# A change to a kernel

A Trainium2 kernel in Tile. Each change is traced through the code before it is run; then its result is given, and at the end why.

## The inputs

From the reference program:

~~~python
D_MODEL = 1024
BATCH = 1
SEQ = 1024
DEPTH = 1
DEC_BATCH = 1
DEC_SEQ = 64
PAST_LEN = 256
CHUNK = 64
N_SB_HEADS = 8
SB_HEAD_DIM = D_MODEL // N_SB_HEADS
D_SB = N_SB_HEADS * SB_HEAD_DIM
SB_BLOCK = 128
N_SG_GROUPS = 4
D_SG = D_MODEL
SG_GROUP_DIM = D_SG // N_SG_GROUPS
SG_CHUNK = 128
N_MEM = 256
N_MEM_HEADS = 4
MEM_HEAD_DIM = D_MODEL // N_MEM_HEADS
D_MEMQ = N_MEM_HEADS * MEM_HEAD_DIM
N_BRANCH = 3
D_FF = -(-8 * D_MODEL // (3 * 256)) * 256
IN_SIZES = (D_SB, D_SB, D_SB, D_SG, D_SG, D_MEMQ)
D_IN = sum(IN_SIZES) + N_BRANCH * D_MODEL
EPS = 1e-6
kernel_name = "stickbreak_gmlp_memory_stream_encoder"
_first_inputs = setup_inputs
_narrow_inputs = setup_inputs
~~~

The reference program's inputs, by name, type and shape:

~~~text
x_prompt: float32 [1, 1024, 1024]
x_sample: float32 [1, 64, 1024]
cache_sb_k: float32 [1, 1, 256, 8, 128]
cache_sb_v: float32 [1, 1, 256, 8, 128]
cache_mem_k: float32 [1, 1, 256, 4, 256]
cache_mem_v: float32 [1, 1, 256, 4, 256]
mem_prompt: float32 [1, 256, 1024]
g_pre_mix: float32 [1, 1024]
w_in: float32 [1, 1024, 9216]
b_gate: float32 [1, 3072]
ln_sg_g: float32 [1, 1024]
ln_sg_b: float32 [1, 1024]
w_spatial: float32 [1, 4, 128, 128]
b_spatial: float32 [1, 4, 128]
g_mem: float32 [1, 1024]
w_mem_kv: float32 [1, 1024, 2048]
w_branch: float32 [1, 3, 1024, 1024]
w_out: float32 [1, 1024, 1024]
g_post_mix: float32 [1, 1024]
g_pre_ffn: float32 [1, 1024]
w_ffn_in: float32 [1, 1024, 5632]
w_ffn_out: float32 [1, 2816, 1024]
g_post_ffn: float32 [1, 1024]
~~~

## The kernel

This version passes the check below. Parts that the changes do not touch are left out, as marked.

~~~python
import math
from contextlib import ExitStack
import concourse.bass as bass
import concourse.tile as tile
from concourse import mybir
from concourse.masks import make_identity
from concourse._compat import with_exitstack
F32 = mybir.dt.float32
F32R = mybir.dt.float32r
AF = mybir.ActivationFunctionType
ALU = mybir.AluOpType
AX = mybir.AxisListType
P = 128
T = 1088
HT = 544
D = 1024
D_FF = 2816
EPS = 1e-6
NSLOT = 40
NSMALL = 11
SUBS = {"a": (0, 256), "b": (256, 288)}
FGROUPS = [6, 6, 5, 5]
SB_LAG = 3
OT = 24
SG_STEP = 6
N_SPLIT = 3
@with_exitstack
def encoder_layer(
    ctx: ExitStack,
    tc: tile.TileContext,
    x_prompt, x_sample, cache_sb_k, cache_sb_v, cache_mem_k, cache_mem_v, mem_prompt,
    g_pre_mix, w_in, b_gate, ln_sg_g, ln_sg_b, w_spatial, b_spatial, g_mem, w_mem_kv,
    w_branch, w_out, g_post_mix, g_pre_ffn, w_ffn_in, w_ffn_out, g_post_ffn,
    y_prompt, y_sample, sb_k_prompt, sb_v_prompt, mem_k_prompt, mem_v_prompt,
    sb_k_sample, sb_v_sample, sg_v_sample,
):
    nc = tc.nc
    ctx.enter_context(tc.manual_schedule())
    keep = ctx.enter_context(tc.tile_pool(name="keep", bufs=1))
    sm = ctx.enter_context(tc.tile_pool(name="sm", bufs=4))
    arena = ctx.enter_context(tc.tile_pool(name="arena", bufs=1))
    ps = ctx.enter_context(tc.tile_pool(name="ps", bufs=2, space=bass.MemoryType.PSUM))
    dram = ctx.enter_context(tc.tile_pool(name="dram", bufs=1, space=bass.MemoryType.DRAM))
    cnt = [0]
    def nm(s):
        cnt[0] += 1
        return f"{s}_{cnt[0]}"
    def A(shape, dt=F32, s="a"):
        return arena.tile(shape, dt, tag="s", name=nm(s), bufs=NSLOT)
    def U(shape, dt=F32, s="u"):
        return arena.tile(shape, dt, tag="u", name=nm(s), bufs=NSMALL)
    def PB():
        return ps.tile([P, 1024], F32, tag="b", name=nm("pb"), bufs=3)
    def PT():
        return ps.tile([P, 512], F32, tag="t", name=nm("pt"), bufs=2)
    def dtile(shape, s):
        return dram.tile(shape, F32, tag=s, name=s)
    def f32(ap):
        return ap.bitcast(F32)
    def f32r(ap):
        return ap.bitcast(F32R)
    def load(dst, src):
        nc.sync.dma_start(dst, src)
    def store(dst, src):
        nc.sync.dma_start(dst, src)
    def act(out, in_, f=AF.Copy, **kw):
        nc.scalar.activation(out, in_, f, **kw)
    def sub(out, a, b):
        nc.vector.tensor_tensor(out, a, b, op=ALU.subtract)
    def add(out, a, b):
        nc.vector.tensor_tensor(out, a, b, op=ALU.add)
    def mul(out, a, b):
        nc.vector.tensor_tensor(out, a, b, op=ALU.mult)
    def split(src, hi, lo):
        act(hi, src)
        sub(lo, src, f32(hi))
    def mm3(out, wh, wl, xh, xl, start, stop):
        nc.tensor.matmul(out, lhsT=wh, rhs=xh, start=start, stop=False)
        nc.tensor.matmul(out, lhsT=wh, rhs=xl, start=False, stop=False)
        nc.tensor.matmul(out, lhsT=wl, rhs=xh, start=False, stop=stop)
    def tp(out, in_):
        nc.tensor.transpose(out, in_, ident)
    ident = keep.tile([P, P], F32, tag="ident", name="ident")
    make_identity(nc, ident)
    mhalf = keep.tile([P, 1], F32, tag="mhalf", name="mhalf")
    nc.vector.memset(mhalf, -0.5)
    cols = keep.tile([P, 64], F32, tag="cols", name="cols")
    zero = keep.tile([P, P], F32, tag="zero", name="zero")
    nc.gpsimd.memset(zero, 0.0)
    c_gmem, c_gpre, c_gffn, c_lng, c_lnb = [cols[:, 8 * i:8 * i + 8] for i in range(5)]
    c_gate = cols[:, 40:64]
    memk = [dtile([P, 1024], f"memk{h}") for h in range(4)]
    memv = [dtile([P, 1024], f"memv{h}") for h in range(4)]
    mqT = [[dtile([P, T], f"mqT{r}{p}") for p in "hl"] for r in range(8)]
    qT = [[dtile([P, T], f"qT{r}{p}") for p in "hl"] for r in range(8)]
    kT = [[dtile([P, T], f"kT{r}{p}") for p in "hl"] for r in range(8)]
    vS = [[dtile([P, 1024], f"vS{r}{p}") for p in "hl"] for r in range(8)]
    v8S = [dtile([64, P], f"v8S{r}") for r in range(8)]
    uT = [dtile([P, T], f"uT{r}") for r in range(8)]
    vgS = dtile([9, P, D], "vgS")
    gsc = [dtile([P, T], f"gsc{r}") for r in range(24)]
    osc = [dtile([8, P, T], f"osc{i}") for i in range(3)]
    x2sc = [dtile([P, D], f"x2sc{t}") for t in range(9)]
    actS = [dtile([P, T], f"actS{f}") for f in range(22)]
    now = [0]
    due = []
    bg = []
    def later(n, fn):
        due.append((now[0] + n, fn))
    def tick(n=1):
        now[0] += 1
        i = 0
        while i < len(due):
            if due[i][0] <= now[0]:
                due.pop(i)[1]()
            else:
                i += 1
        while n > 0 and bg:
            try:
                next(bg[0])
                n -= 1
            except StopIteration:
                bg.pop(0)
    def drain():
        while bg or due:
            tick()
    raws, wops, steps = [], [], []
    raw_t, wop_t = {}, {}
    nraw, nwop = [0], [0]
    RA = [2]
    LA = [2]
    def get_raw(i):
        while nraw[0] <= min(i + RA[0], len(raws) - 1):
            raw_t[nraw[0]] = raws[nraw[0]]()
            nraw[0] += 1
        return raw_t[i]
    def get_wop(i):
        while nwop[0] <= min(i + LA[0], len(wops) - 1):
            wop_t[nwop[0]] = wops[nwop[0]]()
            nwop[0] += 1
        return wop_t[i]
    pos = [0]
    def run(n, bgn=1):
        for _ in range(n):
            ws, fn = steps[pos[0]]
            pos[0] += 1
            tiles = [get_wop(w) for w in ws]
            fn(tiles)
            for w in ws:
                wop_t.pop(w, None)
            tick(bgn)
    def raw_load(srcs, nk):
        def f():
            r = A([P, nk, 256], F32, "raw")
            w = 256 // len(srcs)
            for i, s in enumerate(srcs):
                load(r[:, :, i * w:(i + 1) * w], s.rearrange("(k p) m -> p k m", p=P))
            return r
        raws.append(f)
        return len(raws) - 1
    def wsplit(src, nk=4):
        t = A([P, 2, nk, P], F32R, "whl")
        split(src, t[:, 0], t[:, 1])
        return t
    X = {}
    def x_alloc(name, s):
        n = SUBS[s][1]
        X[name, s] = (A([P, 4, n], F32R, f"Xh{name}{s}"), A([P, 4, n], F32R, f"Xl{name}{s}"))
    PCOL = {"a": (256, 512), "b": (512, 800), "ab": (256, 800)}
    TCOL = {"a": (0, 256), "b": (256, 544), "ab": (0, 544)}
    def strassen_unit(halves, subs, consume):
        r0 = raw_load(halves[0], 4)
        r1 = raw_load(halves[1], 4)
        st = {}
        lo_, hi_ = TCOL[subs]
        pl, ph = PCOL[subs]
        def blk(i):
            r = get_raw(r0 if i in ("11", "21") else r1)
            return r[:, :, :P] if i[0] == "1" else r[:, :, P:]
# ... lines 180 to 197 left out
        def product(w, xname, post):
            wi = mk(w)
            def f(tiles):
                wt = tiles[0]
                pt = PB()
                for s in subs:
                    c0, c1 = PCOL[s]
                    xh, xl = X[xname, s]
                    for k in range(4):
                        mm3(pt[:, c0:c1], wt[:, 0, k, :], wt[:, 1, k, :], xh[:, k, :], xl[:, k, :], k == 0, k == 3)
                post(pt[:, pl:ph])
            steps.append(([wi], f))
        def C(m, t):
            c = st["c"][m]
            return c[:, t * HT:(t + 1) * HT] if subs == "ab" else c[:, t, :]
        def u():
            return U([P, HT])[:, lo_:hi_]
        def p1(pt):
            st["t1"] = u()
            act(st["t1"], pt)
        def p2(pt):
            if subs == "ab":
                st["c"] = [A([P, T], F32, "c") for _ in range(2)]
            else:
                st["c"] = [(U if subs == "a" else A)([P, 2, hi_ - lo_], F32, "c") for _ in range(2)]
            add(C(0, 0), pt, st["t1"])
        def p6(pt):
            st["U2"] = u()
            add(st["U2"], pt, st["t1"])
        def p7(pt):
            st["U3"] = u()
            add(st["U3"], pt, st["U2"])
        def p5(pt):
            add(C(1, 1), pt, st["U3"])
            st["U4"] = u()
            add(st["U4"], pt, st["U2"])
        def p3(pt):
            add(C(0, 1), pt, st["U4"])
        def p4(pt):
            add(C(1, 0), pt, st["U3"])
            consume(subs, st["c"])
        product("A11", "B11", p1)
# ... lines 240 to 245 left out
    CHUNKS = [(0, "a"), (0, "b"), (1, "a"), (1, "b")]
    def xchunk(k, t, s):
        xh, xl = X[f"B{k // 4 + 1}{t + 1}", s]
        return xh[:, k % 4, :], xl[:, k % 4, :]
    def conv_pair(parts, xf, halves, evac, post=None):
        rs = [raw_load(srcs, nk) for srcs, nk in parts]
        def mk(i, m):
            nk = parts[i][1]
            def f():
                return wsplit(get_raw(rs[i])[:, :, m * P:(m + 1) * P], nk)
            wops.append(f)
            return len(wops) - 1
        for m in range(2):
            ws = [mk(i, m) for i in range(len(parts))]
            K = sum(nk for _, nk in parts)
            def f(tiles, m=m, K=K):
                for hi, chunks in enumerate(halves):
                    pt = PB()
                    for (t, s, out) in chunks:
                        k = 0
                        for i, (_, nk) in enumerate(parts):
                            for kk in range(nk):
                                xh, xl = xf(k, t, s)
                                mm3(out(pt), tiles[i][:, 0, kk, :], tiles[i][:, 1, kk, :], xh, xl,
                                    k == 0, k == K - 1)
                                k += 1
                    evac(m, hi, pt)
                    if post:
                        post(m, hi)
                    if hi < len(halves) - 1:
                        tick()
            steps.append((ws, f))
    def cols_of(a, b):
        return lambda pt: pt[:, a:b]
    HALVES = [[(t, "a", cols_of(256, 512)), (t, "b", cols_of(512, 800))] for t in range(2)]
    def tile_rows(i):
        if i < 8:
            return [((i % 2) * HT + (i // 2) * P, P)]
        return [(512, 32), (HT + 512, 32)]
    def segs(i, prompt, sample):
        r = 0
        for t0, n in tile_rows(i):
            a = t0
            while a < t0 + n:
                e = min(t0 + n, 1024) if a < 1024 else t0 + n
                src = prompt[a:e, :] if a < 1024 else sample[a - 1024:e - 1024, :]
                yield src, r, e - a
                r += e - a
                a = e
    def nrows(i):
        return P if i < 8 else 64
    def load_tile(i, prompt, sample, s="xt"):
        t = A([P, D], F32, s)
        if i == 8:
            nc.gpsimd.memset(t[64:, :], 0.0)
        for src, r, n in segs(i, prompt, sample):
            load(t[r:r + n, :], src)
        return t
    def pipeline(seqs):
        n = max(a + len(st) for a, st in seqs)
        for t in range(n):
            for a, st in seqs:
                if 0 <= t - a < len(st):
                    st[t - a]()
            yield
    def rstd_of(ss, n):
        r = sm.tile([P, 1], F32, tag="rstd", name=nm("rstd"))
        nc.vector.tensor_scalar(r, ss, 1.0 / n, EPS, op0=ALU.mult, op1=ALU.add)
        nc.gpsimd.tensor_tensor(r, r, mhalf, op=ALU.pow)
        return r
    def rms_stages(x, out, dve=True):
        d = {}
        def sq():
            ss = sm.tile([P, 1], F32, tag="ss1", name=nm("ss1"))
            xx, oo = x(), out()
            act(A([P, D], F32, "junk") if oo is xx else oo, xx, AF.Square, accum_out=ss)
            d["r"] = rstd_of(ss, D)
        def sc():
            nc.vector.tensor_scalar(out(), x(), d["r"], None, op0=ALU.mult)
        return [sq, sc]
    def tr8(src):
        pt = PB().rearrange("p (k q) -> p k q", k=8)
        for k in range(8):
            tp(pt[:, k, :], src[:, k * P:(k + 1) * P])
        return pt
    def psub(out, a, b):
        nc.gpsimd.tensor_tensor(out, a, b, op=ALU.subtract)
    def form_stages(j, get, gcol):
        s = "a" if j < 2 else "b"
        c = (j % 2) * P if j < 4 else 256
        n = P if j < 4 else 32
        d = {}
        g = gcol.unsqueeze(2).to_broadcast([P, 8, n])
        def put(name, src):
            hi, lo = X[name, s]
            split(src, hi[:, :, c:c + n], lo[:, :, c:c + n])
        def f0():
            if s not in XA:
                XA.add(s)
                for n_ in XN:
                    x_alloc(n_, s)
            b0 = d["b0"] = (A if n == P else U)([P, 8, n], F32, "bt0")
            if j < 4:
                mul(b0, tr8(get(2 * j)), g)
            else:
                p = tr8(get(8))
                b1 = d["b1"] = U([P, 8, n], F32, "bt1")
                mul(b0, p[:, :, :32], g)
                mul(b1, p[:, :, 32:64], g)
        def f1():
            if j < 4:
                b1 = d["b1"] = A([P, 8, n], F32, "bt1")
                mul(b1, tr8(get(2 * j + 1)), g)
            put("B11", d["b0"][:, :4])
        def f2():
            b0, b1 = d["b0"], d["b1"]
            d["v"] = b0[:, :4], b0[:, 4:], b1[:, :4], b1[:, 4:]
            b11, b21, b12, b22 = d["v"]
            psub(b11, b12, b11)
            put("B21", b21)
            put("B22", b22)
        def f3():
            b11, b21, b12, b22 = d["v"]
            psub(b12, b22, b12)
            sub(b22, b22, b11)
            put("T1", b11)
        def f4():
            b11, b21, b12, b22 = d["v"]
            put("T3", b12)
            sub(b21, b21, b22)
            put("T2", b22)
        def f5():
            put("T4", d["v"][1])
        return [f0, f1, f2, f3, f4, f5]
    XA = set()
    XN = ["B11", "B21", "T2", "T3", "T1", "B22", "T4"]
    MH = {}
    def memkv_pair(h, kv):
        col = kv * D + h * 256
        parts = [([w_mem_kv[0, kh * 512:(kh + 1) * 512, col:col + 256]], 4) for kh in range(2)]
        st = {}
        def evac(m, hi, pt):
            if m == 0:
                st["t"] = U([P, 2, 256], F32, "mkT")
            act(st["t"][:, m, :], pt[:, :256])
            if m == 1:
                later(1, fin)
        def fin():
            t = st["t"]
            pt = PT().rearrange("p (m d) -> p m d", m=2)
            for m in range(2):
                for dt in range(2):
# ... lines 398 to 403 left out
            def put():
                store(dst[0, 0, :, h, :].rearrange("(m p) d -> p m d", p=P), o)
                store((memv if kv else memk)[h], f32(hl).rearrange("p s m d -> p (s m d)"))
# ... lines 407 to 413 left out
    def win_halves(col):
        return [[w_in[0, kh * 512:(kh + 1) * 512, col:col + 256]] for kh in range(2)]
    def rows_out(dst, f=None):
        def g(p):
            def consume(subs, c):
                for m in range(2):
                    if f is not None:
                        act(c[m], c[m], f)
                def put():
                    for m in range(2):
                        store(dst[2 * p + m], c[m])
                later(2, put)
            return consume
        return g
    def split_out(dst, c):
        hi = A([P, T], F32R, "rowh")
        act(hi, c)
        sub(c, c, f32(hi))
        def put():
            store(dst[0], f32(hi))
            store(dst[1], c)
        later(2, put)
    def q_out(dst):
        def g(p):
            def consume(subs, c):
                for m in range(2):
                    later(m, lambda m=m: split_out(dst[2 * p + m], c[m]))
            return consume
        return g
    def gates_out(p):
        def consume(subs, c):
            for m in range(2):
                r = 2 * p + m
                act(c[m], c[m], AF.Sigmoid, bias=c_gate[:, r:r + 1])
            def put():
                for m in range(2):
                    store(gsc[2 * p + m], c[m])
            later(2, put)
        return consume
# ... lines 453 to 455 left out
            def g():
                pt = PT()
                blocks = [0, 1, 2, 3] if q == 0 else [4, 5, 6, 7] if q == 1 else [8]
                for i, b in enumerate(blocks):
                    a = b * P if b < 8 else T - P
                    tp(pt[:, i * P:(i + 1) * P], c[:, a:a + P])
                if q < 2:
                    act(o[:, 4 * q:4 * q + 4, :], pt.rearrange("p (i d) -> p i d", i=4))
                else:
                    act(o[64:, 8, :], pt[64:, :P])
                    later(1, lambda: fin(o))
# ... lines 467 to 469 left out
    def tm_store(dst_p, dst_s, h, o):
        store(dst_p[0, 0, :, h, :].rearrange("(j p) d -> p j d", p=P), o[:, :8, :])
        store(dst_s[0, 0, :, h, :], o[64:, 8, :])
    def k_out(p):
        def consume(subs, c):
            for m in range(2):
                h = 2 * p + m
                def fin(o, h=h, m=m):
                    tm_store(sb_k_prompt, sb_k_sample, h, o)
                    later(m, lambda: split_out(kT[h], c[m]))
                transposed(c[m], fin)
        return consume
# ... lines 482 to 485 left out
                def fin(o, h=h):
                    tm_store(sb_v_prompt, sb_v_sample, h, o)
                    store(v8S[h], o[64:, 8, :])
                    hi, lo = A([P, 1024], F32R, "vrh"), A([P, 1024], F32, "vrl")
                    ov = o[:, :8, :].rearrange("p j d -> p (j d)")
                    act(hi, ov)
                    sub(lo, ov, f32(hi))
                    def put():
                        store(vS[h][0], f32(hi))
                        store(vS[h][1], lo)
                    later(2, put)
                transposed(c[m], fin)
        return consume
    def vg_out(p):
        def consume(subs, c):
            for m in range(2):
                ct = 2 * p + m
                act(c[m], c[m], AF.Gelu_apprx_tanh)
                def fin(o, ct=ct):
                    store(vgS[:8, :, ct * P:(ct + 1) * P].rearrange("t p d -> p t d"), o[:, :8, :])
                    store(vgS[8, :64, ct * P:(ct + 1) * P], o[64:, 8, :])
                transposed(c[m], fin)
        return consume
    COL = {n: i * D for i, n in enumerate(["q", "k", "v", "u", "sv", "mq", "g"])}
# ... lines 510 to 514 left out
    BR = [2, 1, 0]
    M = {}
    def load_o(b, t, s):
        o0, n = SUBS[s]
        a = t * HT + o0
        for kh in range(2):
            r = A([P, 4, n], F32, "oraw")
            load(r, osc[b][kh * 4:kh * 4 + 4, :, a:a + n].rearrange("k p n -> p k n"))
            name = f"B{kh + 1}{t + 1}"
            x_alloc(name, s)
            split(r, *X[name, s])
    XR = {}
    def merged_to_x(t):
        a = t * HT
        for s in "ab":
            o0, n = SUBS[s]
            for k2 in range(4):
                if t == 0:
                    XR[s, k2] = (A([P, 2, 2, n], F32R, "Xrh"), A([P, 2, 2, n], F32R, "Xrl"))
                hi, lo = XR[s, k2]
                for k in range(2):
                    split(M["acc"][2 * k2 + k][:, a + o0:a + o0 + n], hi[:, k, t, :], lo[:, k, t, :])
    GROUPS = [(0, 256, [0, 1]), (384, 160, [3, 4]), (256, 128, [2])]
    def halves_of(row, g):
        c, n, _ = GROUPS[g]
        return row.rearrange("p (t n) -> p t n", t=2)[:, :, c:c + n]
    def group_out(pt, g):
        n = GROUPS[g][1]
        return pt[:, :2 * n].rearrange("p (t n) -> p t n", t=2)
    def branch_pair(bi, b, p):
        parts = [([w_branch[0, b, kh * 512:(kh + 1) * 512, p * 256:p * 256 + 256]], 4) for kh in range(2)]
        def evac(m, t, pt):
            c = 2 * p + m
            src = pt[:, 256:800]
            if t == 0:
                g = M["g"] = A([P, T], F32, "grow")
                load(g, gsc[b * 8 + c])
                if bi == 0:
                    M["acc"][c] = A([P, T], F32, "acc")
            dst = M["acc"][c][:, t * HT:(t + 1) * HT]
            g = M["g"][:, t * HT:(t + 1) * HT]
            if bi == 0:
                mul(dst, src, g)
            else:
                mul(g, src, g)
                add(dst, dst, g)
        def post(m, t):
            if p == 3 and m == 1:
                if bi < 2:
                    for s in "ab":
                        load_o(BR[bi + 1], t, s)
                else:
                    merged_to_x(t)
        conv_pair(parts, xchunk, HALVES, evac, post)
    M["acc"] = {}
    for bi, b in enumerate(BR):
        for p in range(4):
            branch_pair(bi, b, p)
    n_branch = len(steps) - n_mem - n_win
    def post_stages(i, get_yT, gpost, res_load, d):
        def ld():
            d["x"] = res_load()
        def tr():
            get = get_yT()
            pt = d["pt"] = PB()
            for m in range(8):
                tp(pt[:, m * P:(m + 1) * P], get(m))
            ss = sm.tile([P, 1], F32, tag="ss1", name=nm("ss2"))
            d["o"] = A([P, D], F32, "o2")
            act(d["o"], pt, AF.Square, accum_out=ss)
            d["r"] = rstd_of(ss, D)
        def sc():
            nc.vector.scalar_tensor_tensor(d["o"], d.pop("pt"), d["r"], gpost, op0=ALU.mult, op1=ALU.mult)
        def res():
            add(d["o"], d["o"], d["x"])
        return [ld, tr, sc, res]
    def tile_cols(Y, i, c):
        j = i // 2
        if i < 8:
            a = j * P - c
            return lambda m: Y[m // 2][:, m % 2, i % 2, a:a + P]
        pad = A([P, 8, P], F32, "ypad")
        nc.gpsimd.memset(pad[:, :, 64:], 0.0)
        for q in range(4):
            nc.vector.tensor_copy(pad[:, 2 * q:2 * q + 2, :64].rearrange("p m (t n) -> p m t n", t=2),
                                  Y[q][:, :, :, 512 - c:544 - c])
        return lambda m: pad[:, m, :]
    def mix_tail(js, Y, c):
        H = {}
        seqs = []
        tiles = [i for j in js for i in ([2 * j, 2 * j + 1] if j < 4 else [8])]
        for n, i in enumerate(tiles):
            d = H[i] = {}
            st = post_stages(i, lambda i=i: tile_cols(Y, i, c), M["gpost"],
                             lambda i=i: load_tile(i, x_prompt[0], x_sample[0], "xres"), d)
            def keep_x2(i=i, d=d):
                later(1, lambda o=d["o"]: store(x2sc[i], o))
            a, b = rms_stages(lambda d=d: d["o"], lambda d=d: d["x"])
            seqs.append((2 * n, st + [lambda a=a, k=keep_x2: (k(), a()), lambda b=b, d=d: (b(), d.pop("o"))]))
        e = 2 * (len(tiles) - 1) + 6
        for q, j in enumerate(js):
            seqs.append((e + 3 * q, form_stages(j, lambda i: H[i].pop("x"), c_gffn)))
        yield from pipeline(seqs)
    def out_pair(s, p):
        parts = [([w_out[0, kh * 512:(kh + 1) * 512, p * 256:p * 256 + 256]], 4) for kh in range(2)]
        c, n = SUBS[s]
        def evac(m_, hi, pt):
            m = 2 * p + m_
            if m == 0:
                M["Y"] = {}
            if m % 2 == 0:
                M["Y"][m // 2] = A([P, 2, 2, n], F32, "yT")
            act(M["Y"][m // 2][:, m % 2], pt.rearrange("p (t c) -> p t c", t=2)[:, :, :n])
            if m == 7:
                bg.append(mix_tail([0, 1] if s == "a" else [2, 3, 4], M["Y"], c))
        def xf(k, t, s_):
            hi, lo = XR[s, k // 2]
            return hi[:, k % 2, t, :], lo[:, k % 2, t, :]
        conv_pair(parts, xf, [[(t, s, cols_of(512 * t, 512 * t + n)) for t in range(2)]], evac)
    for s in "ab":
        for p in range(4):
            out_pair(s, p)
    n_out = len(steps) - n_mem - n_win - n_branch
    def ffn_in_unit(f, subs):
        ca, cb = f * P, D_FF + f * P
        halves = [[w_ffn_in[0, kh * 512:(kh + 1) * 512, ca:ca + P], w_ffn_in[0, kh * 512:(kh + 1) * 512, cb:cb + P]]
                  for kh in range(2)]
        def consume(subs, c):
            act(c[0], c[0], AF.Silu)
            mul(c[0], c[0], c[1])
            dst = actS[f]
            if subs != "ab":
                a, b = TCOL[subs]
                dst = dst.rearrange("p (t n) -> p t n", t=2)[:, :, a:b]
            later(2, lambda: store(dst, c[0]))
        strassen_unit(halves, subs, consume)
    for subs in "ab":
        for f in range(N_SPLIT):
            ffn_in_unit(f, subs)
    for f in range(N_SPLIT, 22):
        ffn_in_unit(f, "ab")
    n_fin = len(steps) - n_mem - n_win - n_branch - n_out
    ACT = {}
    def load_act(f):
        r = A([P, T], F32, "actr")
        load(r, actS[f])
        hi, lo = A([P, T], F32R, "acth"), A([P, T], F32R, "actl")
        split(r, hi, lo)
        ACT[f] = (hi, lo)
    f0 = 0
    fgs = []
    for ng in FGROUPS:
        fgs.append(list(range(f0, f0 + ng)))
        f0 += ng
    def fout_pair(gi, p, g):
        fs = fgs[gi]
        n0 = (len(fs) + 1) // 2
        pr = [(fs[0], n0), (fs[0] + n0, len(fs) - n0)]
        parts = [([w_ffn_out[0, a * P:(a + n) * P, p * 256:p * 256 + 256]], n) for a, n in pr]
        def xf(k, t, s):
            hi, lo = ACT[fs[k]]
            a = t * HT + SUBS[s][0]
            return hi[:, a:a + SUBS[s][1]], lo[:, a:a + SUBS[s][1]]
        def evac(m_, hi, pt):
            m = 2 * p + m_
            if g is None:
                if gi == 0 and hi == 0:
                    M["yacc"][m] = A([P, T], F32, "yacc")
                dst = M["yacc"][m][:, hi * HT:(hi + 1) * HT]
                if gi == 0:
                    nc.vector.tensor_copy(dst, pt[:, 256:800])
                else:
                    add(dst, dst, pt[:, 256:800])
            else:
                dst = halves_of(M["yacc"][m], g)
                add(dst, dst, group_out(pt, g))
                if m == 7:
                    bg.append(ffn_tail(GROUPS[g][2]))
        def post(m_, hi):
            m = 2 * p + m_
            if gi + 1 < len(fgs) and hi == 1 and m < len(fgs[gi + 1]):
                load_act(fgs[gi + 1][m])
        if g is None:
            conv_pair(parts, xf, HALVES, evac, post)
        else:
            conv_pair(parts, lambda k, t, s: tuple(halves_of(r, g) for r in ACT[fs[k]]),
                      [[(0, "", lambda pt: group_out(pt, g))]], evac)
    def yacc_cols(i):
        j = i // 2
        if i < 8:
            a = (i % 2) * HT + j * P
            return lambda m: M["yacc"][m][:, a:a + P]
        pad = A([P, 8, P], F32, "ypad")
        nc.gpsimd.memset(pad[:, :, 64:], 0.0)
        for m in range(8):
            nc.vector.tensor_copy(pad[:, m, :64].rearrange("p (t n) -> p t n", t=2),
                                  M["yacc"][m].rearrange("p (t n) -> p t n", t=2)[:, :, 512:])
        return lambda m: pad[:, m, :]
    def ffn_tail(js):
        seqs = []
        for n, i in enumerate([i for j in js for i in ([2 * j, 2 * j + 1] if j < 4 else [8])]):
            def res_load(i=i):
                xt = A([P, D], F32, "x2r")
                load(xt, x2sc[i])
                return xt
            d = {}
            st = post_stages(i, lambda i=i: yacc_cols(i), M["gpost2"], res_load, d)
            def put(i=i, d=d):
                y = d["o"]
                for dst, r, nr in segs(i, y_prompt[0], y_sample[0]):
                    store(dst, y[r:r + nr, :])
            seqs.append((n, st + [put]))
        yield from pipeline(seqs)
    M["yacc"] = {}
    for gi in range(len(fgs)):
        for g in range(3) if gi == len(fgs) - 1 else (None,):
            for p in range(4):
                fout_pair(gi, p, g)
    n_fout = len(steps) - n_mem - n_win - n_branch - n_out - n_fin
    CR = {}
    def cross_load(h):
# ... lines 736 to 738 left out
        s["q"] = [(A([P, T], F32, "mqh"), A([P, T], F32, "mql")) for _ in range(2)]
        load(s["k"].rearrange("p s m d -> p (s m d)"), memk[h])
        for dt in range(2):
            for i in range(2):
                load(s["q"][dt][i], mqT[2 * h + dt][i])
        load(cc[:, 0], cache_mem_k[0, 0, :, h, :].rearrange("(m p) d -> p m d", p=P))
        load(s["v"].rearrange("p s m d -> p (s m d)"), memv[h])
        load(cc[:, 1], cache_mem_v[0, 0, :, h, :].rearrange("(m p) d -> p m d", p=P))
        s["q"] = [(f32r(a), f32r(b)) for a, b in s["q"]]
        s["k"], s["v"] = f32r(s["k"]), f32r(s["v"])
    def cross_prep(h):
        s = CR[h]
        t = PT().rearrange("p (d m) -> p d m", d=2)
        for dt in range(2):
            for m in range(2):
                tp(t[:, dt, m * P:(m + 1) * P], s["cc"][:, 0, m, dt * P:(dt + 1) * P])
        s["c"] = A([P, 2, 2, 256], F32R, "chl")
        split(t, s["c"][:, 0], s["c"][:, 1])
        s["o"] = [A([P, T], F32, "mosb") for _ in range(2)]
        yield
    def cross_all():
        scale = 256 ** -0.5
        es, pts, sums = {}, {}, {}
        def sc(h, g):
            s = CR[h]
            nt = 4 if g < 2 else 1
            kk = s["k"] if g < 2 else s["c"]
            z = (PB() if g < 2 else PT())[:, :nt * 256].rearrange("p (t m) -> p t m", t=nt)
            for ti in range(nt):
                a = (g * 4 + ti) * P if g < 2 else T - P
                for dt in range(2):
                    qh, ql = s["q"][dt]
                    mm3(z[:, ti, :], qh[:, a:a + P], ql[:, a:a + P], kk[:, 0, dt, :], kk[:, 1, dt, :], dt == 0, dt == 1)
            mx = sm.tile([P, 4], F32, tag="mx", name=nm("mx"))
            sume = sm.tile([P, 4], F32, tag="sume", name=nm("sume"))
            e = A([P, 4, 256], F32, "e")
            nc.vector.tensor_reduce(mx[:, :nt], z, axis=AX.X, op=ALU.max)
            nc.vector.tensor_scalar(mx[:, :nt], mx[:, :nt], -scale, None, op0=ALU.mult)
            for ti in range(nt):
                act(e[:, ti, :], z[:, ti, :], AF.Exp, bias=mx[:, ti:ti + 1], scale=scale,
                    accum_out=sume[:, ti:ti + 1])
            es[h, g], sums[h, g] = e, sume
        def nrm(h, g):
            nt = 4 if g < 2 else 1
            e, sume = es[h, g], sums.pop((h, g))
            nc.vector.reciprocal(sume[:, :nt], sume[:, :nt])
            for ti in range(nt):
                nc.vector.tensor_scalar(e[:, ti, :], e[:, ti, :], sume[:, ti:ti + 1], None, op0=ALU.mult)
        def trp(h, g):
            e = es.pop((h, g))
# ... lines 789 to 825 left out
                def put():
                    for dt in range(2):
                        store(osc[2][2 * h + dt], o[dt])
# ... lines 829 to 851 left out
    SG = {}
# ... lines 853 to 880 left out
    def sg_norm():
        for i in range(9):
# ... lines 883 to 892 left out
            st = sm.tile([P, 2, 6], F32, tag="bnst", name=nm("bnst"))
            mv = sm.tile([P, 2], F32, tag="bnmv", name=nm("bnmv"))
# ... lines 895 to 897 left out
            r = sm.tile([P, 1], F32, tag="rstd", name=nm("rstd"))
# ... lines 899 to 909 left out
    def sg_spatial():
        vus = {}
        def ld(ct):
            sl = slice(ct * P, (ct + 1) * P)
            v, u = A([P, 9, P], F32, "vct"), A([P, T], F32, "urow")
            load(v[:, :8, :], vgS[:8, :, sl].rearrange("t p d -> p t d"))
            load(v[:64, 8, :], vgS[8, :64, sl])
            load(u, uT[ct])
            vus[ct] = v, u
# ... lines 919 to 944 left out
    SB = {}
    def sb_load(h):
        s = SB[h] = {}
        for n, src, w in (("k", kT, T), ("q", qT, T), ("vv", vS, 1024)):
# ... lines 949 to 964 left out
    def sb_prep(h):
        s = SB[h]
        t = PT()
        for m in range(2):
            tp(t[:, m * P:(m + 1) * P], s["c"][:, m, :])
        ks = s["ks"]
        split(t[:, :256], ks[:, 0, :256], ks[:, 1, :256])
        for i in range(2):
            nc.gpsimd.tensor_copy(ks[:, i, 256:], f32(s["k"][i][:, 1024:]))
        yield
    BATCH = [[(0, 0), (2, 128), (1, 512)], [(3, 0), (8, 512)], [(4, 0)], [(5, 0)], [(6, 0)], [(7, 0)]]
    def length(i):
        return 320 if i == 8 else (i + 1) * P
# ... lines 978 to 992 left out
    def sb_all():
        scale = 128 ** -0.5
        masks = sb_masks()
        Ps, As, ATs, osb = {}, {}, {}, {}
        def z(h, b):
# ... lines 998 to 1001 left out
            L = sum(length(i) for i, _ in BATCH[b])
# ... lines 1003 to 1025 left out
        def scan(h, b):
            pr, beta = Ps.pop((h, b)), As[h, b]
            L = sum(length(i) for i, _ in BATCH[b])
            nc.vector.tensor_tensor_scan(pr[:, :L][:, ::-1], pr[:, :L][:, ::-1], masks[b][:, ::-1], 1.0,
                                         op0=ALU.mult, op1=ALU.max)
            mul(beta[:, :L - 1], beta[:, :L - 1], pr[:, 1:L])
        def trp(h, b):
# ... lines 1033 to 1047 left out
            for i, j0, nb in segs_:
# ... lines 1049 to 1058 left out
                for q in range((nb + 3) // 4):
                    n = min(4, nb - 4 * q)
                    hi, lo = ATs[h, g][q]
                    parts.append((t[:, j0 + 4 * q:j0 + 4 * q + n, :], hi[:, :n, o:o + P], lo[:, :n, o:o + P]))
            for src, hi, lo in parts:
                act(hi, src)
            for src, hi, lo in parts:
                sub(lo, src, f32(hi))
        def av(h, g):
            s = SB[h]
            pt = PT()
            if h not in osb:
                osb[h] = A([P, T], F32, "osb")
            if g == 8:
                f = ATs.pop((h, 8))
                for j in range(3):
                    vv = s["c"][:, 2 + j, :] if j < 2 else s["v8"]
                    nc.tensor.matmul(pt[:, :P], lhsT=vv, rhs=f[:, j, :], start=j == 0, stop=j == 2)
                act(osb[h][:, 1024:], pt[:, 64:P])
                return
            vh, vl = s["vv"]
            at = ATs.pop((h, g))
            nb = 2 * g + 2
            for j in range(nb):
                hi, lo = at[j // 4]
                mm3(pt[:, :256], vh[:, j, :], vl[:, j, :], hi[:, j % 4, :], lo[:, j % 4, :], j == 0, j == nb - 1)
            act(osb[h][:, g * 256:(g + 1) * 256], pt[:, :256])
            if g == 3:
                o = osb.pop(h)
                later(2, lambda: store(osc[0][h], o))
                del SB[h]
        AFTER = {0: [0], 1: [1, 8], 3: [2], 5: [3]}
        items = [(h, b) for h in range(8) for b in range(6)]
        prep = iter(())
        N = len(items)
        for n in range(N + SB_LAG + 1):
            if n < N:
# ... lines 1096 to 1103 left out
                if n == N - 1:
                    SB["z_done"] = True
                yield
            if 0 <= n - SB_LAG < N:
                trp(*items[n - SB_LAG])
                yield
            if 0 <= n - 1 < N:
                scan(*items[n - 1])
            next(prep, None)
            if 0 <= n - SB_LAG - 1 < N:
                h, b = items[n - SB_LAG - 1]
                for g in AFTER.get(b, []):
                    av(h, g)
                    yield
    mt = []
    for j in range(2):
        xt = A([P, D], F32, "mt")
        load(xt, mem_prompt[0, j * P:(j + 1) * P, :])
        mt.append(xt)
    get_raw(0)
    vecs = U([64, P], F32, "vecs")
    for r, (v, n) in enumerate(((g_mem, 8), (g_pre_mix, 8), (g_pre_ffn, 8), (ln_sg_g, 8), (ln_sg_b, 8), (b_gate, 24))):
        load(vecs[8 * r:8 * r + n, :], v.rearrange("o (r p) -> (o r) p", p=P))
    pt = PT()
    nc.tensor.transpose(pt[:, :64], vecs, ident[:64, :64])
    nc.vector.tensor_copy(cols, pt[:, :64])
    MH["h"] = [A([P, 4, 256], F32R, "memh") for _ in range(2)]
    MH["l"] = [A([P, 4, 256], F32R, "meml") for _ in range(2)]
    mh = []
    for j in range(2):
        st = rms_stages(lambda j=j: mt[j], lambda j=j: mt[j])
        def fm(j=j):
            bt = A([P, 8, P], F32, "bt")
            mul(bt, tr8(mt[j]), c_gmem.unsqueeze(2).to_broadcast([P, 8, P]))
            for q in range(2):
                split(bt[:, 4 * q:4 * q + 4], MH["h"][q][:, :, j * P:(j + 1) * P],
                      MH["l"][q][:, :, j * P:(j + 1) * P])
        mh.append((j, st + [fm]))
    for _ in pipeline(mh):
        pass
    mt.clear()
    def x_bg():
        H = {}
        seqs = []
        for i in range(9):
            def ld(i=i):
                H[i] = load_tile(i, x_prompt[0], x_sample[0])
            seqs.append((2 * i, [ld] + rms_stages(lambda i=i: H[i], lambda i=i: H[i])))
        for j in range(5):
            seqs.append((2 * min(2 * j + 1, 8) + 3, form_stages(j, lambda i: H.pop(i), c_gpre)))
        yield from pipeline(seqs)
    RA[0] = 1
    bg.append(x_bg())
    run(n_mem, 2)
    drain()
    RA[0] = 2
    run(7 * 8)
    bg.append(sg_norm())
    run(7 * 12)
    bg.append(sg_setup())
    run(7 * 4)
    bg.append(sg_spatial())
    run(n_win - 7 * 25)
    def cross_start():
        cross_load(0)
        yield
        yield
        yield
        yield
        yield from cross_prep(0)
    def other():
        sb_load(0)
        for _ in range(4):
            yield
        yield from sb_prep(0)
        yield from sb_all()
    bg.append(cross_start())
    run(7)
    cr, ot = cross_all(), other()
    for n, _ in enumerate(cr):
        tick(1)
        if n >= OT:
            next(ot)
    while "z_done" not in SB:
        next(ot)
        tick(1)
    LA[0] = 4
    bg.append(ot)
    run(n_branch)
    drain()
    M["gpost"] = A([P, D], F32, "gpost")
    load(M["gpost"], g_post_mix.to_broadcast([P, D]))
    XA.clear()
    M["acc"].clear()
    LA[0] = 2
    run(n_out, 3)
    XR.clear()
    run(7 * N_SPLIT, 2)
    drain()
    del M["gpost"]
    run(n_fin - 7 * N_SPLIT)
    LA[0] = 4
    drain()
    M["gpost2"] = A([P, D], F32, "gpost2")
    load(M["gpost2"], g_post_ffn.to_broadcast([P, D]))
    for f in fgs[0]:
        load_act(f)
    run(n_fout, 2)
    drain()
_INS = ['x_prompt', 'x_sample', 'cache_sb_k', 'cache_sb_v', 'cache_mem_k', 'cache_mem_v', 'mem_prompt',
        'g_pre_mix', 'w_in', 'b_gate', 'ln_sg_g', 'ln_sg_b', 'w_spatial', 'b_spatial', 'g_mem', 'w_mem_kv',
        'w_branch', 'w_out', 'g_post_mix', 'g_pre_ffn', 'w_ffn_in', 'w_ffn_out', 'g_post_ffn']
_OUTS = [((1, 1024, 1024), 'float32'), ((1, 64, 1024), 'float32'),
         ((1, 1, 1024, 8, 128), 'float32'), ((1, 1, 1024, 8, 128), 'float32'),
         ((1, 1, 256, 4, 256), 'float32'), ((1, 1, 256, 4, 256), 'float32'),
         ((1, 1, 64, 8, 128), 'float32'), ((1, 1, 64, 8, 128), 'float32'),
         ((1, 1, 64, 1024), 'float32')]
def kernel(**inputs):
    import numpy as _np
    import concourse.bacc as _bacc
    import concourse.tile as _tile
    from concourse import mybir as _mybir
    from concourse.bass_utils import run_bass_kernel_spmd as _run
    nc = _bacc.Bacc("TRN2", target_bir_lowering=False, num_devices=1)
    arrays, args = {}, []
    for name in _INS:
        a = _np.ascontiguousarray(inputs[name])
        arrays[f"in_{name}_dram"] = a
        args.append(nc.dram_tensor(f"in_{name}_dram", a.shape, _mybir.dt.from_np(a.dtype), kind="ExternalInput").ap())
    for i, (shape, dtype) in enumerate(_OUTS):
        dt = _mybir.dt.from_np(_np.dtype(dtype))
        args.append(nc.dram_tensor(f"out_{i}_dram", shape, dt, kind="ExternalOutput").ap())
# ... lines 1236 to 1240 left out
~~~

## The check

Each version is built for the chip and then run in the instruction-level simulator with its race detector on. The run must end, and the outputs must be finite and agree with the reference within bounds. A version can fail by a data race, a semaphore race, a deadlock, NaN or inf, wrong values, a read of memory that it has not written, or a refusal by the build. The simulator fills memory that was never written with NaN and refuses most reads of bytes that still belong to an earlier tile. Tile gives a tile its slot at its first write; tiles of one tag take their slots in the order in which the code first writes them, while other ready work may be reordered; a deadlock over slots is found when the kernel is built.

## Change 1, to the kernel above

~~~diff
--- before.py
+++ after.py
@@ -79,16 +79,20 @@
         nc.tensor.matmul(out, lhsT=wh, rhs=xl, start=False, stop=False)
         nc.tensor.matmul(out, lhsT=wl, rhs=xh, start=False, stop=stop)
     def tp(out, in_):
-        nc.tensor.transpose(out, in_, ident)
+        n = in_.shape[0]
+        nc.tensor.transpose(out, in_, ident[:n, :n])
     ident = keep.tile([P, P], F32, tag="ident", name="ident")
     make_identity(nc, ident)
     mhalf = keep.tile([P, 1], F32, tag="mhalf", name="mhalf")
     nc.vector.memset(mhalf, -0.5)
-    cols = keep.tile([P, 64], F32, tag="cols", name="cols")
+    cols = keep.tile([P, 80], F32, tag="cols", name="cols")
     zero = keep.tile([P, P], F32, tag="zero", name="zero")
     nc.gpsimd.memset(zero, 0.0)
     c_gmem, c_gpre, c_gffn, c_lng, c_lnb = [cols[:, 8 * i:8 * i + 8] for i in range(5)]
     c_gate = cols[:, 40:64]
+    c_gpm, c_gpf = cols[:, 64:72], cols[:, 72:80]
+    ones1 = keep.tile([P, 1], F32, tag="ones1", name="ones1")
+    nc.vector.memset(ones1, 1.0)
     memk = [dtile([P, 1024], f"memk{h}") for h in range(4)]
     memv = [dtile([P, 1024], f"memv{h}") for h in range(4)]
     mqT = [[dtile([P, T], f"mqT{r}{p}") for p in "hl"] for r in range(8)]
@@ -295,9 +299,7 @@
     def nrows(i):
         return P if i < 8 else 64
     def load_tile(i, prompt, sample, s="xt"):
-        t = A([P, D], F32, s)
-        if i == 8:
-            nc.gpsimd.memset(t[64:, :], 0.0)
+        t = A([P, D], F32, s)[:nrows(i)]
         for src, r, n in segs(i, prompt, sample):
             load(t[r:r + n, :], src)
         return t
@@ -309,24 +311,26 @@
                     st[t - a]()
             yield
     def rstd_of(ss, n):
-        r = sm.tile([P, 1], F32, tag="rstd", name=nm("rstd"))
+        r = sm.tile([P, 1], F32, tag="rstd", name=nm("rstd"))[:ss.shape[0]]
         nc.vector.tensor_scalar(r, ss, 1.0 / n, EPS, op0=ALU.mult, op1=ALU.add)
-        nc.gpsimd.tensor_tensor(r, r, mhalf, op=ALU.pow)
+        nc.gpsimd.tensor_tensor(r, r, mhalf[:ss.shape[0]], op=ALU.pow)
         return r
-    def rms_stages(x, out, dve=True):
+    def rms_stages(x, out):
         d = {}
         def sq():
-            ss = sm.tile([P, 1], F32, tag="ss1", name=nm("ss1"))
             xx, oo = x(), out()
-            act(A([P, D], F32, "junk") if oo is xx else oo, xx, AF.Square, accum_out=ss)
+            n = xx.shape[0]
+            ss = sm.tile([P, 1], F32, tag="ss1", name=nm("ss1"))[:n]
+            act(A([P, D], F32, "junk")[:n] if oo is xx else oo, xx, AF.Square, accum_out=ss)
             d["r"] = rstd_of(ss, D)
         def sc():
-            nc.vector.tensor_scalar(out(), x(), d["r"], None, op0=ALU.mult)
+            act(out(), x(), scale=d["r"])
         return [sq, sc]
     def tr8(src):
         pt = PB().rearrange("p (k q) -> p k q", k=8)
+        n = src.shape[0]
         for k in range(8):
-            tp(pt[:, k, :], src[:, k * P:(k + 1) * P])
+            tp(pt[:, k, :n], src[:, k * P:(k + 1) * P])
         return pt
     def psub(out, a, b):
         nc.gpsimd.tensor_tensor(out, a, b, op=ALU.subtract)
@@ -571,49 +575,48 @@
         for p in range(4):
             branch_pair(bi, b, p)
     n_branch = len(steps) - n_mem - n_win
-    def post_stages(i, get_yT, gpost, res_load, d):
+    def post_stages(i, cols_y, cols_sq, res_load, d):
+        n = nrows(i)
         def ld():
             d["x"] = res_load()
         def tr():
-            get = get_yT()
-            pt = d["pt"] = PB()
+            get_y, get_sq = cols_y(), cols_sq()
+            pt = d["pt"] = PB()[:n]
+            s1 = PT()[:n, :1]
             for m in range(8):
-                tp(pt[:, m * P:(m + 1) * P], get(m))
-            ss = sm.tile([P, 1], F32, tag="ss1", name=nm("ss2"))
-            d["o"] = A([P, D], F32, "o2")
-            act(d["o"], pt, AF.Square, accum_out=ss)
-            d["r"] = rstd_of(ss, D)
+                nc.tensor.matmul(s1, lhsT=get_sq(m), rhs=ones1, start=m == 0, stop=m == 7)
+            for m in range(8):
+                tp(pt[:, m * P:(m + 1) * P], get_y(m))
+            d["r"] = rstd_of(s1, D)
         def sc():
-            nc.vector.scalar_tensor_tensor(d["o"], d.pop("pt"), d["r"], gpost, op0=ALU.mult, op1=ALU.mult)
-        def res():
-            add(d["o"], d["o"], d["x"])
-        return [ld, tr, sc, res]
+            d["o"] = A([P, D], F32, "o2")[:n]
+            nc.vector.scalar_tensor_tensor(d["o"], d.pop("pt"), d["r"], d["x"], op0=ALU.mult, op1=ALU.add)
+        return [ld, tr, sc]
     def tile_cols(Y, i, c):
-        j = i // 2
+        a = i // 2 * P - c
         if i < 8:
-            a = j * P - c
             return lambda m: Y[m // 2][:, m % 2, i % 2, a:a + P]
-        pad = A([P, 8, P], F32, "ypad")
-        nc.gpsimd.memset(pad[:, :, 64:], 0.0)
+        pad = U([P, 8, 64], F32, "ypad")
         for q in range(4):
-            nc.vector.tensor_copy(pad[:, 2 * q:2 * q + 2, :64].rearrange("p m (t n) -> p m t n", t=2),
-                                  Y[q][:, :, :, 512 - c:544 - c])
+            nc.vector.tensor_copy(pad[:, 2 * q:2 * q + 2, :].rearrange("p m (t n) -> p m t n", t=2),
+                                  Y[q][:, :, :, a:a + 32])
         return lambda m: pad[:, m, :]
-    def mix_tail(js, Y, c):
+    def mix_tail(js, Y, SQ, c):
         H = {}
         seqs = []
         tiles = [i for j in js for i in ([2 * j, 2 * j + 1] if j < 4 else [8])]
         for n, i in enumerate(tiles):
             d = H[i] = {}
-            st = post_stages(i, lambda i=i: tile_cols(Y, i, c), M["gpost"],
+            st = post_stages(i, lambda i=i: tile_cols(Y, i, c), lambda i=i: tile_cols(SQ, i, c),
                              lambda i=i: load_tile(i, x_prompt[0], x_sample[0], "xres"), d)
             def keep_x2(i=i, d=d):
-                later(1, lambda o=d["o"]: store(x2sc[i], o))
+                later(1, lambda o=d["o"]: store(x2sc[i][:nrows(i)], o))
             a, b = rms_stages(lambda d=d: d["o"], lambda d=d: d["x"])
             seqs.append((2 * n, st + [lambda a=a, k=keep_x2: (k(), a()), lambda b=b, d=d: (b(), d.pop("o"))]))
-        e = 2 * (len(tiles) - 1) + 6
+        e = 2 * (len(tiles) - 1) + 5
         for q, j in enumerate(js):
-            seqs.append((e + 3 * q, form_stages(j, lambda i: H[i].pop("x"), c_gffn)))
+            i = min(2 * j + 1, 8)
+            seqs.append((2 * tiles.index(i) + 5, form_stages(j, lambda i: H[i].pop("x"), c_gffn)))
         yield from pipeline(seqs)
     def out_pair(s, p):
         parts = [([w_out[0, kh * 512:(kh + 1) * 512, p * 256:p * 256 + 256]], 4) for kh in range(2)]
@@ -621,12 +624,14 @@
         def evac(m_, hi, pt):
             m = 2 * p + m_
             if m == 0:
-                M["Y"] = {}
+                M["Y"], M["SQ"] = {}, {}
             if m % 2 == 0:
-                M["Y"][m // 2] = A([P, 2, 2, n], F32, "yT")
-            act(M["Y"][m // 2][:, m % 2], pt.rearrange("p (t c) -> p t c", t=2)[:, :, :n])
+                M["Y"][m // 2], M["SQ"][m // 2] = A([P, 2, 2, n], F32, "yT"), A([P, 2, 2, n], F32, "ysq")
+            src = pt.rearrange("p (t c) -> p t c", t=2)[:, :, :n]
+            act(M["Y"][m // 2][:, m % 2], src, scale=c_gpm[:, m:m + 1])
+            act(M["SQ"][m // 2][:, m % 2], src, AF.Square)
             if m == 7:
-                bg.append(mix_tail([0, 1] if s == "a" else [2, 3, 4], M["Y"], c))
+                bg.append(mix_tail([0, 1] if s == "a" else [2, 3, 4], M["Y"], M["SQ"], c))
         def xf(k, t, s_):
             hi, lo = XR[s, k // 2]
             return hi[:, k % 2, t, :], lo[:, k % 2, t, :]
@@ -687,9 +692,16 @@
                     add(dst, dst, pt[:, 256:800])
             else:
                 dst = halves_of(M["yacc"][m], g)
+                n = GROUPS[g][1]
+                if m == 0:
+                    M["SQ"] = {}
+                if m % 2 == 0:
+                    M["SQ"][m // 2] = A([P, 2, 2, n], F32, "ysq")
                 add(dst, dst, group_out(pt, g))
+                act(M["SQ"][m // 2][:, m % 2], dst, AF.Square)
+                act(dst, dst, scale=c_gpf[:, m:m + 1])
                 if m == 7:
-                    bg.append(ffn_tail(GROUPS[g][2]))
+                    bg.append(ffn_tail(GROUPS[g][2], M["SQ"], GROUPS[g][0]))
         def post(m_, hi):
             m = 2 * p + m_
             if gi + 1 < len(fgs) and hi == 1 and m < len(fgs[gi + 1]):
@@ -700,25 +712,24 @@
             conv_pair(parts, lambda k, t, s: tuple(halves_of(r, g) for r in ACT[fs[k]]),
                       [[(0, "", lambda pt: group_out(pt, g))]], evac)
     def yacc_cols(i):
-        j = i // 2
+        c = i // 2 * P
         if i < 8:
-            a = (i % 2) * HT + j * P
+            a = (i % 2) * HT + c
             return lambda m: M["yacc"][m][:, a:a + P]
-        pad = A([P, 8, P], F32, "ypad")
-        nc.gpsimd.memset(pad[:, :, 64:], 0.0)
+        pad = U([P, 8, 64], F32, "ypad")
         for m in range(8):
-            nc.vector.tensor_copy(pad[:, m, :64].rearrange("p (t n) -> p t n", t=2),
-                                  M["yacc"][m].rearrange("p (t n) -> p t n", t=2)[:, :, 512:])
+            nc.vector.tensor_copy(pad[:, m, :].rearrange("p (t n) -> p t n", t=2),
+                                  M["yacc"][m].rearrange("p (t n) -> p t n", t=2)[:, :, c:c + 32])
         return lambda m: pad[:, m, :]
-    def ffn_tail(js):
+    def ffn_tail(js, SQ, c):
         seqs = []
         for n, i in enumerate([i for j in js for i in ([2 * j, 2 * j + 1] if j < 4 else [8])]):
             def res_load(i=i):
-                xt = A([P, D], F32, "x2r")
-                load(xt, x2sc[i])
+                xt = A([P, D], F32, "x2r")[:nrows(i)]
+                load(xt, x2sc[i][:nrows(i)])
                 return xt
             d = {}
-            st = post_stages(i, lambda i=i: yacc_cols(i), M["gpost2"], res_load, d)
+            st = post_stages(i, lambda i=i: yacc_cols(i), lambda i=i: tile_cols(SQ, i, c), res_load, d)
             def put(i=i, d=d):
                 y = d["o"]
                 for dst, r, nr in segs(i, y_prompt[0], y_sample[0]):
@@ -1121,12 +1132,13 @@
         load(xt, mem_prompt[0, j * P:(j + 1) * P, :])
         mt.append(xt)
     get_raw(0)
-    vecs = U([64, P], F32, "vecs")
-    for r, (v, n) in enumerate(((g_mem, 8), (g_pre_mix, 8), (g_pre_ffn, 8), (ln_sg_g, 8), (ln_sg_b, 8), (b_gate, 24))):
+    vecs = U([80, P], F32, "vecs")
+    for r, (v, n) in enumerate(((g_mem, 8), (g_pre_mix, 8), (g_pre_ffn, 8), (ln_sg_g, 8), (ln_sg_b, 8), (b_gate, 24),
+                            (g_post_mix, 8), (g_post_ffn, 8))):
         load(vecs[8 * r:8 * r + n, :], v.rearrange("o (r p) -> (o r) p", p=P))
     pt = PT()
-    nc.tensor.transpose(pt[:, :64], vecs, ident[:64, :64])
-    nc.vector.tensor_copy(cols, pt[:, :64])
+    tp(pt[:, :80], vecs)
+    nc.vector.tensor_copy(cols, pt[:, :80])
     MH["h"] = [A([P, 4, 256], F32R, "memh") for _ in range(2)]
     MH["l"] = [A([P, 4, 256], F32R, "meml") for _ in range(2)]
     mh = []
@@ -1191,8 +1203,6 @@
     bg.append(ot)
     run(n_branch)
     drain()
-    M["gpost"] = A([P, D], F32, "gpost")
-    load(M["gpost"], g_post_mix.to_broadcast([P, D]))
     XA.clear()
     M["acc"].clear()
     LA[0] = 2
@@ -1200,14 +1210,16 @@
     XR.clear()
     run(7 * N_SPLIT, 2)
     drain()
-    del M["gpost"]
-    run(n_fin - 7 * N_SPLIT)
+    run(n_fin - 7 * N_SPLIT - 7)
+    def fout_start():
+        yield
+        for f in fgs[0]:
+            load_act(f)
+            yield
+    bg.append(fout_start())
+    run(7)
     LA[0] = 4
     drain()
-    M["gpost2"] = A([P, D], F32, "gpost2")
-    load(M["gpost2"], g_post_ffn.to_broadcast([P, D]))
-    for f in fgs[0]:
-        load_act(f)
     run(n_fout, 2)
     drain()
 _INS = ['x_prompt', 'x_sample', 'cache_sb_k', 'cache_sb_v', 'cache_mem_k', 'cache_mem_v', 'mem_prompt',
~~~

### Trace

1. The diff in order.
 - `tp` slices `ident[:n, :n]` by the partitions of `in_`.
 - `cols` grows from 64 to 80 columns. `c_gpm` is columns 64:72, `c_gpf` is 72:80, and `ones1` [128,1] is new.
 - `load_tile` returns 64 rows for tile 8 and loses its memset. `rstd_of`, `rms_stages` and `tr8` follow the partition count. `sc` moves to ScalarE.
 - `post_stages` gets the sum of squares by matmul against `ones1` into a `t` PSUM tile, and adds the residual in `sc`.
 - `tile_cols` and `yacc_cols` use `U` pads [128,8,64].
 - `mix_tail` takes `SQ` and starts `form_stages` earlier.
 - `out_pair` and `fout_pair` write `SQ` (tag `s`) and scale by the gain columns.
 - `vecs` becomes [80,128], its load loop gains two vectors, and it is transposed by `tp`.
 - `gpost` and `gpost2` are removed, and `load_act` for the first group moves into `fout_start`.

2. `tp`. For a 128-row input the slice is the full `ident`, so older full-height calls are unchanged. For `tr8` of tile 8, `in_` is [64,128], the identity is [64,64], and the output is `pt[:, k, :64]`, i.e. [128,64]. `form_stages` j=4 reads `p[:, :, :32]` and `p[:, :, 32:64]`, both inside what was written. This closes.

3. The removed memset. Does any reader still touch rows 64:128 of tile 8? `load_tile` returns `[:nrows(i)]`, so `xx.shape[0]` is 64. `ss`, the junk tile, `rstd_of` and `mhalf[:ss.shape[0]]` are all cut to 64. `segs(8)` yields rows from 512 (32 of them) and from 1056 (32 of them), filling rows 0..63. `x2sc[i][:nrows(i)]` is stored and reloaded at the same size. The part of `x2sc[8]` left unwritten is not read in the printed lines.

4. `post_stages` shapes. `get_sq(m)` is [128,n] as lhsT, `ones1` is [128,1], and the output `s1` is [n,1]; the contraction runs over 128 channel partitions, and eight values of m cover 1024 channels. The start flag is set at m=0 only, and the group has a PT bank to itself. The Trainium skill's PSUM page says the first matmul clears the bits of the whole bank in the quadrants it writes, so a group alone in its bank accumulates correctly. The transposes go to the `b` tile, a different bank. `rstd_of` reads PSUM on VectorE and writes SBUF `r`; the GpSimd pow touches only SBUF. Legal.

5. Index ranges of `tile_cols`. For s="b", c=256: tile 8 gives a = 512-256 = 256 and columns 256:288 of n=288. For FFN group 1, c=384 and n=160: tile 6 gives a=0, tile 8 gives a=128 and columns 128:160. Group 2, tile 4: a = 256-256 = 0, 0:128. The pad takes 8*64*4 = 2048 bytes, below the 544*4 = 2176 of other `u` tiles. All in range.

6. `mix_tail` timing. A tile's stages are now ld, tr, sc, (keep, sq), scale: five, so tile index n finishes at tick 2n+4. `form_stages` starts at 2n+5, where n is the index of its second tile; f0 reads the first tile, finished at 2n+2, and f1 reads the second at 2n+6. For j=4, `min(9, 8)` is 8, the last tile. No stage pops an `x` too early. `e` is computed and unused.

7. Scaling semantics. In `out_pair`, `M["Y"]` is the source times `c_gpm`, and `SQ` is the unscaled square: rstd(y)·(y·g)+x matches the old formula. In `fout_pair`, `SQ` is taken from `dst` before `act(dst, dst, scale=...)`, and the groups' columns 0:256, 384:544 and 256:384 are disjoint, so none is scaled twice. This needs gain values actually present in `cols[:, 64:80]`.

8. Who writes `vecs`, and under which rows? The loop is `for r, (v, n) in enumerate(...)` with `load(vecs[8 * r:8 * r + n, :], ...)`. By hand:
 - r=0 g_mem: rows 0:8.
 - r=1 g_pre_mix: 8:16.
 - r=2 g_pre_ffn: 16:24.
 - r=3 ln_sg_g: 24:32.
 - r=4 ln_sg_b: 32:40.
 - r=5 b_gate, n=24: 40:64.
 - r=6 g_post_mix, n=8: `8 * r` is 48, so rows 48:56.
 - r=7 g_post_ffn: rows 56:64.

 The start is computed from the position in the list, not from a running row count. `b_gate` takes three groups of eight but one index. So the two new vectors land over `b_gate` rows 8..23, and rows 64:80 of `vecs` get no write at all.

9. Does anything else fill rows 64:80? `vecs = U([80, P], F32, "vecs")` is followed only by these loads. No memset precedes the transpose. `tp(pt[:, :80], vecs)` then has `n = 80` and reads all 80 rows against `ident[:80, :80]`. Before the change the loop ended at r=5 and filled 64 rows exactly, with a [64,128] tile; so the read of unwritten rows is new.

10. What do those bytes hold? `vecs` is the first printed write of a `u` tile: `raw_load` uses `A`, `mt` uses `A`, and the units that call `U` run only in later steps. Thus partitions 64..79 of that slot are fresh memory, filled with NaN. The transpose is a product with the identity, so those rows enter the contraction as NaN; even if treated as pure movement, `cols[:, 64:80]` becomes NaN, and `c_gpm` and `c_gpf` would poison both post norms.

11. The overlap of rows 48:64 between the b_gate load and the two later loads: is it a race? The same tile is written twice and Tile tracks write after write, so it is ordered. The consequence is wrong gate biases for rows 8..23 of `c_gate`, a separate value fault met later, in `gates_out`.

12. Remaining places, briefly. `fout_start` yields once, then loads `fgs[0]` (six entries, two `s` slots each plus a transient raw) while the last FFN unit runs; `actS[0..5]` were stored many units earlier. The total of live `s` tiles there cannot be closed fully, because `strassen_unit` is partly left out. `sg_norm`, `sg_spatial` and the other partly omitted functions are not needed for the finding.

13. Weighing. The unwritten rows 64:80 of `vecs` are read on every schedule, in the setup before any weight step. The gate overwrite is also certain but shows later, and slot pressure in `fout_start` is only possible. The forecast is a failure at the transpose of `vecs`: a read of memory never written, with NaN as its visible form if the simulator lets the read through.

Verdict before the run: it reads memory that it has not written, or goes out of bounds (chance of passing: 2 in 100).

### Result

The version produced NaN or inf.

~~~text
NonfiniteError: pt_7_249 has 2048 nan elements, 20%
~~~

## Trying a fix

Steps 8 to 10 found it: `vecs` rows 64:80 are never loaded. `pt_7_249` has 128 x 80 = 10240 transposed elements; 16 unwritten rows give 128 x 16 = 2048 NaN, 20%. Correct start rows also cure step 11's overwritten `b_gate`.

~~~diff
--- before.py
+++ after.py
@@ -1134,5 +1134,5 @@
     get_raw(0)
     vecs = U([80, P], F32, "vecs")
-    for r, (v, n) in enumerate(((g_mem, 8), (g_pre_mix, 8), (g_pre_ffn, 8), (ln_sg_g, 8), (ln_sg_b, 8), (b_gate, 24),
+    for r, (v, n) in zip((0, 1, 2, 3, 4, 5, 8, 9), ((g_mem, 8), (g_pre_mix, 8), (g_pre_ffn, 8), (ln_sg_g, 8), (ln_sg_b, 8), (b_gate, 24),
                             (g_post_mix, 8), (g_post_ffn, 8))):
         load(vecs[8 * r:8 * r + n, :], v.rearrange("o (r p) -> (o r) p", p=P))
~~~

With indices 8 and 9, `8 * r` gives rows 64:72 and 72:80, which match `c_gpm` and `c_gpf`; `b_gate` keeps 40:64, and all 80 rows are written once. No tile or slot count changes, and the failing version had already passed the build, so a slot deadlock is unlikely. The remaining risk is a fault in the later norms or tails that the early NaN hid; their printed shapes and column ranges agree. Chance of passing: 90 in 100.

The patched version passed the check.

The pass confirms that the start rows were the fault, that the slots hold in the build and that the later norms hold in the simulator; the patched version was not run on a chip. The patch cures it: the eight loads now fill rows 0:80 without overlap. It adds no order and gives up no overlap and no part of the change. The start indices are now written by hand, so another vector needs its own entry.

## Why change 1 failed

A start of `8 * r` equals the running row count only while each earlier entry has 8 rows. Before the change `b_gate`, the one entry with 24, came last, so no later start depended on its size.

A chip would be harmed too (not run): `c_gpm` and `c_gpf` would hold whatever those rows contained, and rows 8..23 of the gate bias would be post-norm gains.

The trace in hindsight. Steps 8 to 10 decided it: the hand-run load loop, the missing writer of rows 64:80, and the 80-row transpose. The result settles the choice that step 13 left open: the read was let through and NaN was reported. Step 10's first reading, that the rows enter a contraction as NaN, is not what the simulator did: NaN times zero is NaN, so a contraction would spread it to all 80 columns, while 2048 of 10240 elements is 16 columns, as in the step's second reading, pure movement.

Recounted, the rows of step 8, the bytes of step 5 (2048 against 2176) and the ticks of step 6 (2n+4, 2n+5) hold. Step 12 rested on left-out lines for the slot count, and said so; the failing version already had `fout_start` and had passed the build, so that doubt closes at the build. The second fault, the overwritten gate biases of step 11, is absent from the patched version.

To carry over. When entries are appended to a packed load loop whose start is computed as index times a fixed size, check whether any entry that is no longer last differs in rows from that size, and list which rows of the enlarged tile are written before the first read that covers them.
